# A change to a kernel

A Trainium2 kernel in Tile. Each change is traced through the code before it is run; then its result is given, and at the end why.

## The inputs

From the reference program:

~~~python
D_MODEL = 1024
BATCH = 1
SEQ = 512
DEPTH = 2
A_HEADS = 16
A_KV_HEADS = 4
A_HEAD_DIM = 64
A_REP = A_HEADS // A_KV_HEADS
IDX_HEADS = 8
IDX_DIM = 64
IDX_TOPK_MAX = 256
Q_BLOCK = 128
A_Q = A_HEADS * A_HEAD_DIM
A_KV = A_KV_HEADS * A_HEAD_DIM
A_IN = A_Q + 2 * A_KV + IDX_HEADS * IDX_DIM + IDX_DIM + IDX_HEADS
A_SPLITS = (A_Q, A_Q + A_KV, A_Q + 2 * A_KV, A_Q + 2 * A_KV + IDX_HEADS * IDX_DIM,
            A_Q + 2 * A_KV + IDX_HEADS * IDX_DIM + IDX_DIM)
B_HEADS = 4
B_DK = D_MODEL // 2 // B_HEADS
B_DV = D_MODEL // B_HEADS
B_GATE_RANK = 16
B_GATE_TAU = 16.0
B_CHUNK = 64
B_QK = B_HEADS * B_DK
B_V = B_HEADS * B_DV
B_IN = 2 * B_QK + 2 * B_V + B_GATE_RANK
B_SPLITS = (B_QK, 2 * B_QK, 2 * B_QK + B_V, 2 * B_QK + 2 * B_V)
D_FF = 4 * D_MODEL
ROPE_THETA = 500000.0
ROT_DIM = A_HEAD_DIM // 4
LN_EPS = 1e-5
RMS_EPS = 1e-6
DN_ALPHA = (2 * DEPTH) ** 0.25
DN_BETA = (8 * DEPTH) ** -0.25
N_A_LAYERS = (DEPTH + 1) // 2
N_B_LAYERS = DEPTH // 2
def setup_inputs(seed: int = 0) -> dict:
    key = jax.random.key(seed)
    ks = jax.random.split(key, 16)
    f32 = jnp.float32
    def nrm(k, shape, fan_in, scale=1.0):
        return jax.random.normal(k, shape, f32) * (scale * fan_in ** -0.5)
    x = jax.random.normal(ks[0], (BATCH, SEQ, D_MODEL), f32)
    positions = jnp.broadcast_to(jnp.arange(SEQ, dtype=jnp.int32), (BATCH, SEQ))
    a_w_in = nrm(ks[1], (N_A_LAYERS, D_MODEL, A_IN), D_MODEL)
    a_w_o = nrm(ks[2], (N_A_LAYERS, A_Q, D_MODEL), A_Q, DN_BETA)
    b_w_in = nrm(ks[3], (N_B_LAYERS, D_MODEL, B_IN), D_MODEL)
    b_w_a2 = nrm(ks[4], (N_B_LAYERS, B_GATE_RANK, B_QK), B_GATE_RANK)
    b_b_a = 0.1 * jax.random.normal(ks[5], (N_B_LAYERS, B_QK), f32)
    b_g_norm = 1.0 + 0.02 * jax.random.normal(ks[6], (N_B_LAYERS, B_DV), f32)
    b_w_o = nrm(ks[7], (N_B_LAYERS, B_V, D_MODEL), B_V, DN_BETA)
    ln_mix_g = 1.0 + 0.02 * jax.random.normal(ks[8], (DEPTH, D_MODEL), f32)
    ln_mix_b = 0.02 * jax.random.normal(ks[9], (DEPTH, D_MODEL), f32)
    mlp_w_up = nrm(ks[10], (DEPTH, D_MODEL, D_FF), D_MODEL)
    mlp_w_down = nrm(ks[11], (DEPTH, D_FF, D_MODEL), D_FF, DN_BETA)
    ln_mlp_g = 1.0 + 0.02 * jax.random.normal(ks[12], (DEPTH, D_MODEL), f32)
    ln_mlp_b = 0.02 * jax.random.normal(ks[13], (DEPTH, D_MODEL), f32)
    return {'x': x, 'positions': positions, 'a_w_in': a_w_in, 'a_w_o': a_w_o,
            'b_w_in': b_w_in, 'b_w_a2': b_w_a2, 'b_b_a': b_b_a, 'b_g_norm': b_g_norm, 'b_w_o': b_w_o,
            'ln_mix_g': ln_mix_g, 'ln_mix_b': ln_mix_b, 'mlp_w_up': mlp_w_up, 'mlp_w_down': mlp_w_down,
            'ln_mlp_g': ln_mlp_g, 'ln_mlp_b': ln_mlp_b}
def setup_inputs(seed=0):
    import zlib
    import numpy as np
    out = dict(_drawn_inputs(seed))
    spreads = {}
    factors = {'b_b_a': 5.9, 'b_g_norm': 8.0}
    for name, (base, spread) in spreads.items():
        noise = np.random.default_rng([zlib.crc32(name.encode()), seed]).standard_normal(out[name].shape)
        drawn = base * np.exp(spread * noise) if base else spread * noise
        out[name] = __import__('jax').numpy.asarray(drawn.astype(out[name].dtype))
    for name, factor in factors.items():
        out[name] = (out[name] * factor).astype(out[name].dtype)
    return out
~~~

## The kernel

This version passes the check below. Parts that the changes do not touch are left out, as marked.

~~~python
from contextlib import ExitStack
import concourse.bass as bass
import concourse.tile as tile
from concourse import mybir
F32 = mybir.dt.float32
F32R = mybir.dt.float32r
I32 = mybir.dt.int32
U8 = mybir.dt.uint8
AF = mybir.ActivationFunctionType
OP = mybir.AluOpType
PSUM = bass.MemoryType.PSUM
P = 128
SEQ = 512
NT = SEQ // P
DM = 1024
KT = DM // P
DEPTH = 2
DFF = 4 * DM
ALPHA = float((2 * DEPTH) ** 0.25)
LN_EPS = 1e-5
RMS_EPS = 1e-6
A_H, A_KV, A_D = 16, 4, 64
IDX_H = 8
TOP_K = min(256, SEQ // 4)
C_K = A_H * A_D
C_V = C_K + A_KV * A_D
C_IQ = C_V + A_KV * A_D
# ... lines 28 to 30 left out
B_H, B_DK, B_DV = 4, 128, 256
RANK = 16
TAU = 16.0
LEVELS = [64, 32, 16, 8, 4, 2, 1]
NEG_MASKED = -3.0e38
NEG_TAKEN = -3.4e38
NEG_SPLIT = -3.2e38
# ... lines 38 to 43 stand in the diff
    p = np.arange(P)[:, None]
    f = np.arange(P)[None, :]
    inv = (500000.0 ** (-np.arange(0, 16, 2, dtype=np.float64) / 16.0)).astype(np.float32)
    parts = [
        ("ident", np.eye(P)),
        ("cmin", np.where(f <= p, 3.4e38, NEG_MASKED)),
        ("cbias", np.where(f <= p, 0.0, -BIG)),
        ("reset", np.broadcast_to((np.arange(SEQ)[None, :] % P) > 0, (P, SEQ))),
        ("inv", np.broadcast_to(inv, (P, 8))),
    ]
    off = 0
    for name, a in parts:
        _CF[name] = (off, a.shape[1])
        off += a.shape[1]
    cf = np.concatenate([a.astype(np.float32) for _, a in parts], axis=1)
    cu = np.stack([((p // (2 * h)) == (f // (2 * h))) & (p % (2 * h) < h) & (f % (2 * h) >= h) for h in LEVELS], axis=1)
    return np.ascontiguousarray(cf), np.ascontiguousarray(cu.reshape(P, -1).astype(np.float32))
def row_bcast(ap, n):
    return bass.AP(tensor=ap.tensor, offset=ap.offset, ap=[[0, P], [1, n]])
class Trunk:
    def __init__(self, tc, es):
        self.tc, self.nc = tc, tc.nc
        self.const = es.enter_context(tc.tile_pool(name="const", bufs=1))
        self.small = es.enter_context(tc.tile_pool(name="small", bufs=4))
        self.raw_p = es.enter_context(tc.tile_pool(name="raw", bufs=RAW_BUFS))
# ... lines 69 to 80 stand in the diff
            nc.sync.dma_start(raw[:, :nk, :n],
                              w[r0:r0 + nk * P, c0:c0 + n].rearrange("(k p) c -> p k c", p=P))
            for u in range(nk // 2):
                hi = self.w_p.tile([P, 2, 512], F32R, name="w_hi")
# ... lines 85 to 101 stand in the diff
        mmul(out, lhs[0], rhs[1], start=False, stop=False)
        mmul(out, lhs[1], rhs[0], start=False, stop=last)
    def natural(self, units, t, c0, n):
        ps = self.mm.tile([P, 512], F32, name="ps")
        tok = slice(t * P, (t + 1) * P)
        for k in range(KT):
            w = units[(k // 4, k % 4)]
            self.mm3(ps[:, :n], (self.XT[:, 0, k, tok], self.XT[:, 1, k, tok]),
                     (w[0][:, c0:c0 + n], w[1][:, c0:c0 + n]), k == 0, k == KT - 1)
        return ps
    def featmajor(self, units, c0, m, tok0, ntok):
        ps = self.mm.tile([P, 512], F32, name="ps")
        tok = slice(tok0, tok0 + ntok)
# ... lines 115 to 119 left out
    def to_xt(self, src, t):
        nc = self.nc
        tok = slice(t * P, (t + 1) * P)
        for half in range(2):
            tps = self.tp.tile([P, 4, P], F32, name="tps")
            for j in range(4):
                k = half * 4 + j
                nc.tensor.transpose(tps[:, j, :], src[:, k * P:(k + 1) * P], self.ident)
            ks = slice(half * 4, half * 4 + 4)
            nc.scalar.copy(self.XT[:, 0, ks, tok], tps)
            nc.vector.tensor_sub(self.XT[:, 1, ks, tok], tps, self.XT[:, 0, ks, tok].bitcast(F32))
    def newton(self, r, v, n=1):
        nc = self.nc
        shape = [P, r.shape[1]]
        for _ in range(n):
            t = self.small.tile(shape, F32, name="nt")
            nc.vector.tensor_mul(t, r, r)
            nc.vector.tensor_mul(t, t, v)
            nc.vector.tensor_scalar(t, t, -0.5, 1.5, op0=OP.mult, op1=OP.add)
            nc.vector.tensor_mul(r, r, t)
    def rsqrt(self, v):
        nc = self.nc
        shape = [P, v.shape[1]]
        s = self.small.tile(shape, F32, name="rs")
        r = self.small.tile(shape, F32, name="rr")
# ... lines 145 to 148 left out
    def rsqrt_bits(self, v):
        nc = self.nc
        shape = [P, v.shape[1]]
        i = self.small.tile(shape, I32, name="ri")
        r = self.small.tile(shape, F32, name="rr")
        nc.vector.tensor_scalar(i, v.bitcast(I32), 1, None, op0=OP.logical_shift_right)
        nc.vector.tensor_scalar(r.bitcast(I32), i, -1.0, float(0x5F3759DF), op0=OP.mult, op1=OP.add)
        self.newton(r, v, 3)
        return r
    def layer_norm(self, y, g, b, dst):
        nc = self.nc
        stats = self.small.tile([P, 2, 6], F32, name="stats")
        mv = self.small.tile([P, 2], F32, name="mv")
        for i in range(2):
            nc.vector.bn_stats(stats[:, i, :], y[:, i * 512:(i + 1) * 512])
        nc.vector.bn_aggr(mv, stats)
        ve = self.small.tile([P, 1], F32, name="ve")
        nc.vector.tensor_scalar_add(ve, mv[:, 1:2], LN_EPS)
        r = self.rsqrt(ve)
        nc.vector.scalar_tensor_tensor(y, y, mv[:, 0:1], g, op0=OP.subtract, op1=OP.mult)
        nc.vector.scalar_tensor_tensor(dst, y, r, b, op0=OP.mult, op1=OP.add)
    def ln_params(self, pool, g, b):
        gb = pool.tile([P, 2, DM], F32, name="lngb")
# ... lines 172 to 191 stand in the diff
        with tc.tile_pool(name="gb", bufs=1) as gb_p, tc.tile_pool(name="h", bufs=8) as h_p, \
                tc.tile_pool(name="mt", bufs=2) as mt:
            gb = self.ln_params(gb_p, ln_g, ln_b)
            hidden = {}
            def evac_up(ps, hT, a, n):
# ... lines 197 to 199 left out
                nc.vector.scalar_tensor_tensor(h2[:, :n], ps[:, :n], 0.0, r[:, :n], op0=OP.max, op1=OP.mult)
                nc.scalar.copy(hT[:, 0, a:a + n], h2[:, :n])
                nc.vector.tensor_sub(hT[:, 1, a:a + n], h2[:, :n], hT[:, 0, a:a + n].bitcast(F32))
            def up(g):
                u = self.next_panel()
                hs = [h_p.tile([P, 2, SEQ], F32R, name="hT") for _ in range(4)]
# ... lines 206 to 208 left out
                        ps = self.featmajor(u, f * P, P, a, step)
                        evac_up(ps, hs[f], a, step)
                hidden[g] = hs
            def down(g):
                u = self.next_panel()
# ... lines 214 to 220 stand in the diff
                        for k in range(4):
                            self.mm3(ps, (hs[k][:, 0, tok], hs[k][:, 1, tok]), u[(half, k)], k == 0, k == 3)
                        if g == 0:
                            nc.vector.scalar_tensor_tensor(y[:, cs], y[:, cs], ALPHA, ps, op0=OP.mult, op1=OP.add)
                        else:
                            nc.vector.tensor_add(y[:, cs], y[:, cs], ps)
                    if g == G - 1:
                        self.layer_norm(y, gb[:, 0, :], gb[:, 1, :], y)
                        if out is None:
                            self.to_xt(y, t)
# ... lines 231 to 236 left out
            down(G - 1)
    def rotary_tables(self, positions, inv):
        nc = self.nc
        with self.tc.tile_pool(name="rot", bufs=1) as rp:
            cnt = [0]
# ... lines 242 to 253 stand in the diff
            c2 = round((two_pi - c1) * 2 ** 19) / 2 ** 19
            c3 = two_pi - c1 - c2
            magic = 12582912.0
            def rnd(src, scale, back):
                a, b = T(), T()
                nc.vector.tensor_scalar(a, src, scale, magic, op0=OP.mult, op1=OP.add)
                nc.vector.tensor_scalar(b, a, magic, back, op0=OP.subtract, op1=OP.mult)
                return b
            n = rnd(ang, 1.0 / two_pi, 1.0)
            nh = rnd(n, 1.0 / 4096.0, 4096.0)
            nl = T()
            nc.vector.tensor_sub(nl, n, nh)
            r = ang
            for src, c in ((nh, c1), (nl, c1), (nh, c2), (nl, c2), (n, c3)):
                r2 = T()
                nc.vector.scalar_tensor_tensor(r2, src, -c, r, op0=OP.mult, op1=OP.add)
                r = r2
            lim = 3.1415925
            rc = T()
            nc.vector.tensor_scalar(rc, r, lim, -lim, op0=OP.min, op1=OP.max)
            nc.scalar.activation(self.sin, rc, AF.Sin)
            neg = T()
            nc.vector.tensor_scalar(neg, rc, -1.0, None, op0=OP.mult)
            ra = T()
            nc.vector.tensor_tensor(ra, rc, neg, op=OP.max)
            rb = T()
            nc.vector.tensor_scalar(rb, ra, -1.0, 1.5707963267948966, op0=OP.mult, op1=OP.add)
            nc.scalar.activation(self.cos, rb, AF.Sin)
    def rotate(self, src, dst, t, h):
        nc = self.nc
        c = self.cos[:, t, None, None, :].to_broadcast([P, h, 2, 8])
        s = self.sin[:, t, None, :].to_broadcast([P, h, 8])
        nc.scalar.copy(dst[:, :, 16:64], src[:, :, 16:64])
        a = self.rt.tile([P, 8, 2, 8], F32, name="rot_c")
        b = self.rt.tile([P, 8, 2, 8], F32, name="rot_s")
        nc.vector.tensor_tensor(a[:, :h], src[:, :, 0:16].rearrange("p h (two e) -> p h two e", two=2), c, op=OP.mult)
        nc.vector.tensor_tensor(b[:, :h, 0, :], src[:, :, 8:16], s, op=OP.mult)
        nc.vector.tensor_tensor(b[:, :h, 1, :], src[:, :, 0:8], s, op=OP.mult)
        nc.vector.tensor_sub(dst[:, :, 0:8], a[:, :h, 0, :], b[:, :h, 0, :])
        nc.vector.tensor_add(dst[:, :, 8:16], a[:, :h, 1, :], b[:, :h, 1, :])
    def split_heads(self, nat, h):
        nc = self.nc
        hl = self.rt.tile([P, 8, P], F32R, name="hl")
        nc.scalar.copy(hl[:, :h, 0:64], nat)
        nc.vector.tensor_sub(hl[:, :h, 64:128], nat, hl[:, :h, 0:64].bitcast(F32))
        return hl
    def stack_q(self, src, t, h, dst):
        nc = self.nc
        nat = self.rt.tile([P, 8, 64], F32, name="nat")
        self.rotate(src.rearrange("p (h d) -> p h d", d=64), nat[:, :h, :], t, h)
        hl = self.split_heads(nat[:, :h, :], h)
        for a in range(0, h, 4):
            m = min(4, h - a)
            tps = self.tp.tile([P, 4, P], F32R, name="tps")
            for j in range(m):
                nc.tensor.transpose(tps[:, j, :], hl[:, a + j, :], self.ident_r)
            nc.scalar.copy(dst[:, a:a + m, :], tps[:, :m, :].bitcast(F32))
    def stack_k(self, src, t, h, dst):
        nc = self.nc
        nat = self.rt.tile([P, 8, 64], F32, name="nat")
        self.rotate(src.rearrange("p (h d) -> p h d", d=64), nat[:, :h, :], t, h)
        hl = self.rt.tile([P, 8, P], F32R, name="hl").rearrange("p (h c) (r d) -> p h c r d", c=2, r=2)
        n2 = nat[:, :h, None, :].to_broadcast([P, h, 2, 64])
        nc.scalar.copy(hl[:, :h, 0], n2)
        nc.vector.tensor_sub(hl[:, :h, 1], n2, hl[:, :h, 0].bitcast(F32))
        for a in range(0, h, 2):
            m = min(2, h - a)
            tps = self.tp.tile([P, 4, P], F32R, name="tps")
            for j in range(m):
                for c in range(2):
# ... lines 324 to 333 stand in the diff
            sc = [None] + [ap.tile([P, (b + 1) * P], F32, name=f"sc{b}") for b in range(1, NT)]
            with tc.tile_pool(name="idx", bufs=1) as ip, tc.tile_pool(name="idt", bufs=2) as it:
                iqT = ip.tile([P, NT - 1, IDX_H, P], F32R, name="iqT")
                ikT = ip.tile([P, 2, SEQ], F32R, name="ikT")
# ... lines 338 to 343 stand in the diff
                        self.stack_q(ps[:, 0:192], t, 3, iqT[:, t - 1, 5:8, :])
                        nc.vector.tensor_scalar(iw[:, t, :], ps[:, 256:264], IDX_H ** -0.5, A_D ** -0.5,
                                                op0=OP.mult, op1=OP.mult)
                    else:
                        ps = self.natural(u, t, 192, 64)
                        self.stack_k(ps[:, 0:64], t, 1, ikT[:, None, :, t * P:(t + 1) * P])
                u = self.next_panel()
                for t in range(1, NT):
                    ps = self.natural(u, t, 0, 320)
                    self.stack_q(ps[:, 0:320], t, 5, iqT[:, t - 1, 0:5, :])
                for b in range(1, NT):
                    W = (b + 1) * P
                    for h in range(IDX_H):
                        ps = self.mm.tile([P, 512], F32, name="ps")
                        nc.tensor.matmul(ps[:, :W], iqT[:, b - 1, h, :], ikT[:, 0, :W], start=True, stop=False)
                        nc.tensor.matmul(ps[:, :W], iqT[:, b - 1, h, :], ikT[:, 1, :W], start=False, stop=True)
                        r = it.tile([P, 512], F32, name="r")
                        nc.scalar.activation(r[:, :W], ps[:, :W], AF.Relu)
                        if h == 0:
                            nc.vector.tensor_scalar(sc[b], r[:, :W], iw[:, b, h:h + 1], None, op0=OP.mult)
                        else:
                            nc.vector.scalar_tensor_tensor(sc[b], r[:, :W], iw[:, b, h:h + 1], sc[b],
                                                           op0=OP.mult, op1=OP.add)
                    nc.vector.tensor_tensor(sc[b][:, W - P:], sc[b][:, W - P:], self.cmin, op=OP.min)
            def top_k():
                for b in range(1, NT):
                    for i in range(TOP_K // 8):
# ... lines 371 to 373 left out
                        if i == TOP_K // 8 - 1:
                            nc.vector.tensor_scalar(sc[b], sc[b], NEG_SPLIT, -BIG, op0=OP.is_ge, op1=OP.mult)
                        if i % 4 == 3:
                            yield
            def logits(b, g):
                W = (b + 1) * P
                mb = self.cbias if b == 0 else sc[b]
                pr = pp.tile([P, 4, 512], F32, name="pr")
                mx = self.small.tile([P, 4], F32, name="mx")
# ... lines 383 to 390 stand in the diff
                    nc.scalar.activation(pr[:, j, :W], pr[:, j, :W], AF.Exp, bias=mx[:, j:j + 1], scale=-1.0)
                return pr
            def values(b, g, pr, on):
                pTs = []
                for kb in range(b + 1):
                    tps = self.tp.tile([P, 4, P], F32, name="tps")
                    for j in range(4):
                        nc.tensor.transpose(tps[:, j, :], pr[:, j, kb * P:(kb + 1) * P], self.ident)
                    pT = ptp.tile([P, 4, P], F32, name="pT")
                    if kb % 2:
                        nc.vector.tensor_copy(pT, tps)
                    else:
                        nc.scalar.copy(pT, tps)
                    pTs.append(pT)
                po = self.mm.tile([P, 512], F32, name="ps")
# ... lines 406 to 411 left out
                nc.vector.tensor_tensor(on[:, g * 256:(g + 1) * 256].rearrange("p (j d) -> p j d", d=64),
                                        po[:, :, 0:64], rc[:, :, None].to_broadcast([P, 4, 64]), op=OP.mult)
            def blocks():
                steps = [(b, g) for b in range(NT) for g in range(A_KV)]
                on = None
                for i, (b, g) in enumerate(steps):
                    pr = logits(b, g) if i == 0 else ahead
                    if i + 1 < len(steps):
                        ahead = logits(*steps[i + 1])
                    if g == 0:
                        on = op_.tile([P, DM], F32, name="on")
                    values(b, g, pr, on)
                    if g == A_KV - 1:
                        self.to_xt(on, b)
                    yield
            with tc.tile_pool(name="p", bufs=2) as pp, tc.tile_pool(name="pT", bufs=6) as ptp, \
                    tc.tile_pool(name="on", bufs=1) as op_:
                tk, bl = top_k(), blocks()
                u = self.next_panel()
                for t in range(NT):
                    ps = self.natural(u, t, 0, 512)
# ... lines 433 to 456 stand in the diff
            bT = gp.tile([P, B_H, SEQ], F32, name="gb")
            S = gp.tile([P, B_H, B_DV], F32, name="S")
# ... lines 459 to 465 stand in the diff
            nc.vector.tensor_sub(ll, low_raw, lh.bitcast(F32))
            ps = self.mm.tile([P, 512], F32, name="ps")
            for k in range(KT):
                self.mm3(ps[:RANK, :], (lh[:, k, :], ll[:, k, :]), (self.XT[:, 0, k, :], self.XT[:, 1, k, :]),
                         k == 0, k == KT - 1)
            aT = gp.tile([RANK, SEQ], F32, name="aT")
            nc.scalar.copy(aT, ps[:RANK, :])
            zs = gate.rearrange("p t d -> p (t d)")
            for h in range(B_H):
                ps = self.mm.tile([P, 512], F32, name="ps")
                nc.tensor.matmul(ps, wa2[:, h * P:(h + 1) * P], aT, start=True, stop=True)
                nc.vector.tensor_scalar(zs[:, h * SEQ:(h + 1) * SEQ], ps, ba[:, h:h + 1], 0.0, op0=OP.add, op1=OP.min)
                nc.scalar.activation(bT[:, h, :], ps, AF.Abs, bias=ba[:, h:h + 1])
                nc.scalar.activation(bT[:, h, :], bT[:, h, :], AF.Exp, scale=-1.0)
            nc.scalar.activation(bT, bT, AF.Ln, bias=1.0)
            for h in range(B_H):
                nc.vector.tensor_sub(bT[:, h, :], zs[:, h * SEQ:(h + 1) * SEQ], bT[:, h, :])
                nc.vector.tensor_tensor_scan(bT[:, h, :], self.reset, bT[:, h, :], 0.0, op0=OP.mult, op1=OP.add)
            u = self.next_panel()
            for h in range(B_H):
                ps = self.featmajor(u, h * P, P, 0, SEQ)
                nc.scalar.copy(kT[:, h, :], ps)
            u = self.next_panel()
            for h in range(B_H):
                ps = self.featmajor(u, h * P, P, 0, SEQ)
                nc.scalar.activation(qT[:, h, :], ps, AF.Copy, scale=B_DK ** -0.5)
# ... lines 492 to 520 stand in the diff
                eb = gt.tile([P, B_H, P], F32, name="eb", bufs=1)
# ... lines 522 to 528 stand in the diff
                    nc.tensor.matmul(o[h], AT[c][:, h, :], vh[h], start=True, stop=c == 0)
# ... lines 530 to 548 stand in the diff
                            for j in range(2):
                                h = 2 * a + j
# ... lines 551 to 559 stand in the diff
                for h in range(B_H):
# ... lines 561 to 590 stand in the diff
    x, out = x[0], out[0]
    wa, wao = a_w_in[0], a_w_o[0]
    wb, wbo = b_w_in[0], b_w_o[0]
    def panel(w, c0, n):
        return [(w, 0, 4, c0, n), (w, 4 * P, 4, c0, n)]
# ... lines 596 to 603 left out
    with ExitStack() as es:
        T = Trunk(tc, es)
        T.panels = ([panel(wa, 1856, 264), panel(wa, C_IQ, 320), panel(wa, C_K, 512), panel(wa, 0, 512),
                     panel(wa, 512, 512), panel(wao, 0, 512), panel(wao, 512, 512)] + mlp_panels(0)
                    + [panel(wb, 1024, 512), panel(wb, 512, 512), panel(wb, 0, 512), panel(wb, 1536, 512),
# ... lines 609 to 641 stand in the diff
            nc.gpsimd.dma_start(low_raw, wb[:, 3072:3088].rearrange("(k p) c -> p k c", p=P))
            wa2 = gc.tile([RANK, 512], F32, name="wa2")
            nc.gpsimd.dma_start(wa2, b_w_a2[0])
            ba = gc.tile([P, B_H], F32, name="ba")
            nc.gpsimd.dma_start(ba, b_b_a[0].rearrange("(h p) -> p h", p=P))
# ... lines 647 to 654 stand in the diff
def kernel(**inputs):
    import numpy as _np
    import concourse.bacc as _bacc
    import concourse.tile as _tile
    from concourse import mybir as _mybir
# ... lines 660 to 662 left out
    def add(name, a):
        arrays[f"in_{name}_dram"] = a
        args.append(nc.dram_tensor(f"in_{name}_dram", a.shape, _mybir.dt.from_np(a.dtype), kind="ExternalInput").ap())
    for name in _INS:
        add(name, _np.ascontiguousarray(inputs[name]))
    cf, cu = _consts()
    add("const_tables", cf)
    add("const_masks", cu)
    args.append(nc.dram_tensor("out_0_dram", (1, SEQ, DM), F32, kind="ExternalOutput").ap())
# ... lines 672 to 675 left out
~~~

## The check

Each version is built for the chip and then run in the instruction-level simulator with its race detector on. The run must end, and the outputs must be finite and agree with the reference within bounds. A version can fail by a data race, a semaphore race, a deadlock, NaN or inf, wrong values, a read of memory that it has not written, or a refusal by the build. The simulator fills memory that was never written with NaN and refuses most reads of bytes that still belong to an earlier tile. Tile gives a tile its slot at its first write; tiles of one tag take their slots in the order in which the code first writes them, while other ready work may be reordered; a deadlock over slots is found when the kernel is built.

## Change 1, to the kernel above

~~~diff
--- before.py
+++ after.py
@@ -38,6 +38,7 @@
 BIG = 1.0e30
 W_BUFS = 6
 RAW_BUFS = 2
+POOL_SPLIT = (1, 2, 3, 4)
 _CF = {}
 def _consts():
     import numpy as np
@@ -69,12 +70,14 @@
         self.w_p = es.enter_context(tc.tile_pool(name="w", bufs=W_BUFS))
         self.mm = es.enter_context(tc.tile_pool(name="mm", bufs=6, space=PSUM))
         self.tp = es.enter_context(tc.tile_pool(name="tp", bufs=2, space=PSUM))
-        self.lo_eng = self.nc.vector
+        self.big = es.enter_context(tc.tile_pool(name="big", bufs=4))
         self.panels = []
         self.loaded = []
         self.taken = 0
-    def _load(self, specs):
-        nc = self.nc
+    def _load(self, i):
+        nc = self.nc
+        specs = self.panels[i]
+        lo_eng = nc.gpsimd if i in POOL_SPLIT else nc.vector
         units = {}
         for ci, (w, r0, nk, c0, n) in enumerate(specs):
             raw = self.raw_p.tile([P, 4, 512], F32, name="raw")
@@ -85,17 +88,22 @@
                 lo = self.w_p.tile([P, 2, 512], F32R, name="w_lo")
                 src = raw[:, 2 * u:2 * u + 2, :n]
                 nc.scalar.copy(hi[:, :, :n], src)
-                self.lo_eng.tensor_sub(lo[:, :, :n], src, hi[:, :, :n].bitcast(F32))
+                lo_eng.tensor_sub(lo[:, :, :n], src, hi[:, :, :n].bitcast(F32))
                 for j in range(2):
                     units[(ci, 2 * u + j)] = (hi[:, j, :n], lo[:, j, :n])
         return units
+    def prefetch(self, n):
+        while len(self.loaded) < min(len(self.panels), n):
+            self.loaded.append(self._load(len(self.loaded)))
     def next_panel(self, ahead=1):
-        while len(self.loaded) < min(len(self.panels), self.taken + 1 + ahead):
-            self.loaded.append(self._load(self.panels[len(self.loaded)]))
+        self.prefetch(self.taken + 1 + ahead)
         u = self.loaded[self.taken]
         self.loaded[self.taken] = None
         self.taken += 1
         return u
+    def token_tiles(self):
+        pair = [self.big.tile([P, 2, DM], F32, name="big") for _ in range(NT // 2)]
+        return [pair[t // 2][:, t % 2, :] for t in range(NT)]
     def mm3(self, out, lhs, rhs, first, last):
         mmul = self.nc.tensor.matmul
         mmul(out, lhs[0], rhs[0], start=first, stop=False)
@@ -172,20 +180,20 @@
         self.nc.gpsimd.dma_start(gb[:, 0, :], row_bcast(g, DM))
         self.nc.gpsimd.dma_start(gb[:, 1, :], row_bcast(b, DM))
         return gb
-    def out_product(self, g, b):
-        nc = self.nc
+    def out_first(self, u, t):
+        y = self.xn[t][:, :512]
+        ps = self.natural(u, t, 0, 512)
+        self.nc.vector.scalar_tensor_tensor(y, y, ALPHA, ps, op0=OP.mult, op1=OP.add)
+    def out_second(self, g, b):
         with self.tc.tile_pool(name="gb", bufs=1) as gb_p:
             gb = self.ln_params(gb_p, g, b)
-            for n in range(2):
-                u = self.next_panel()
-                cs = slice(n * 512, (n + 1) * 512)
-                for t in range(NT):
-                    ps = self.natural(u, t, 0, 512)
-                    y = self.xn[:, t, :]
-                    nc.vector.scalar_tensor_tensor(y[:, cs], y[:, cs], ALPHA, ps, op0=OP.mult, op1=OP.add)
-                    if n == 1:
-                        self.layer_norm(y, gb[:, 0, :], gb[:, 1, :], y)
-                        self.to_xt(y, t)
+            u = self.next_panel()
+            for t in range(NT):
+                y = self.xn[t]
+                ps = self.natural(u, t, 0, 512)
+                self.nc.vector.scalar_tensor_tensor(y[:, 512:], y[:, 512:], ALPHA, ps, op0=OP.mult, op1=OP.add)
+                self.layer_norm(y, gb[:, 0, :], gb[:, 1, :], y)
+                self.to_xt(y, t)
     def mlp(self, ln_g, ln_b, out):
         nc, tc = self.nc, self.tc
         G = DFF // 512
@@ -214,7 +222,7 @@
                 hs = hidden.pop(g)
                 for t in range(NT):
                     tok = slice(t * P, (t + 1) * P)
-                    y = self.xn[:, t, :]
+                    y = self.xn[t]
                     for half in range(2):
                         cs = slice(half * 512, (half + 1) * 512)
                         ps = self.mm.tile([P, 512], F32, name="ps")
@@ -242,12 +250,14 @@
             def T(dt=F32):
                 cnt[0] += 1
                 return rp.tile([P, NT, 8], dt, name=f"rot{cnt[0]}")
-            pos_i = rp.tile([P, NT], I32, name="pos_i")
-            pos_f = rp.tile([P, NT], F32, name="pos_f")
-            nc.gpsimd.dma_start(pos_i, positions.rearrange("o (t p) -> p (o t)", p=P))
+            pos_i = rp.tile([NT, P], I32, name="pos_i")
+            pos_f = rp.tile([NT, P], F32, name="pos_f")
+            nc.gpsimd.dma_start(pos_i, positions.rearrange("o (t p) -> (o t) p", p=P))
             nc.vector.tensor_copy(pos_f, pos_i)
+            tps = self.tp.tile([P, 4, P], F32, name="tps")
+            nc.tensor.transpose(tps[:, 0, :NT], pos_f, self.ident[:NT, :NT])
             ang = T()
-            nc.vector.tensor_tensor(ang, pos_f[:, :, None].to_broadcast([P, NT, 8]),
+            nc.vector.tensor_tensor(ang, tps[:, 0, :NT, None].to_broadcast([P, NT, 8]),
                                     inv[:, None, :].to_broadcast([P, NT, 8]), op=OP.mult)
             two_pi = 6.283185307179586
             c1 = 6.28125
@@ -324,10 +334,10 @@
                     nc.tensor.transpose(tps[:, 2 * j + c, :],
                                         hl[:, a + j, c].rearrange("p r d -> p (r d)"), self.ident_r)
             nc.scalar.copy(dst[:, a:a + m], tps[:, :2 * m, :].bitcast(F32).rearrange("p (h c) s -> p h c s", c=2))
-    def attention(self):
+    def attention(self, x, xs):
         nc, tc = self.nc, self.tc
         with tc.tile_pool(name="att", bufs=1) as ap, tc.tile_pool(name="rt", bufs=2) as self.rt:
-            qT = ap.tile([P, NT, A_H, P], F32R, name="qT")
+            qT = [self.big.tile([P, A_H, P], F32R, name="big") for _ in range(NT)]
             kT = ap.tile([P, A_KV, 2, SEQ], F32R, name="kT")
             vn = ap.tile([P, NT, A_KV, 65], F32, name="vn")
             nc.vector.memset(vn[:, :, :, 64:65], 1.0)
@@ -338,6 +348,7 @@
                 iw = ip.tile([P, NT, IDX_H], F32, name="iw")
                 u = self.next_panel()
                 for t in range(NT):
+                    self.to_xt(xs[t], t)
                     if t > 0:
                         ps = self.natural(u, t, 0, 264)
                         self.stack_k(ps[:, 192:256], t, 1, ikT[:, None, :, t * P:(t + 1) * P])
@@ -383,8 +394,8 @@
                 for j in range(4):
                     h = g * 4 + j
                     ps = self.mm.tile([P, 512], F32, name="ps")
-                    nc.tensor.matmul(ps[:, :W], qT[:, b, h, :], kT[:, g, 0, :W], start=True, stop=False)
-                    nc.tensor.matmul(ps[:, :W], qT[:, b, h, :], kT[:, g, 1, :W], start=False, stop=True)
+                    nc.tensor.matmul(ps[:, :W], qT[b][:, h, :], kT[:, g, 0, :W], start=True, stop=False)
+                    nc.tensor.matmul(ps[:, :W], qT[b][:, h, :], kT[:, g, 1, :W], start=False, stop=True)
                     nc.vector.tensor_tensor_reduce(out=pr[:, j, :W], in0=ps[:, :W], in1=mb[:, :W],
                                                    scale=-(A_D ** -0.5), scalar=3.0e38, op0=OP.add, op1=OP.min,
                                                    accum_out=mx[:, j:j + 1])
@@ -433,24 +444,35 @@
                     nc.scalar.copy(vn[:, t, :, 0:64], ps[:, 256:512].rearrange("p (h d) -> p h d", d=64))
                     self.stack_k(ps[:, 0:256], t, A_KV, kT[:, :, :, t * P:(t + 1) * P])
                     next(tk, None)
-                for n in range(2):
-                    u = self.next_panel()
-                    for t in range(NT):
-                        ps = self.natural(u, t, 0, 512)
-                        self.stack_q(ps, t, 8, qT[:, t, n * 8:(n + 1) * 8, :])
-                        next(tk, None)
-                        if n == 1:
+                u = self.next_panel()
+                for t in range(NT):
+                    ps = self.natural(u, t, 0, 512)
+                    self.stack_q(ps, t, 8, qT[t][:, 0:8, :])
+                    next(tk)
+                u = self.next_panel()
+                for t in range(NT):
+                    ps = self.natural(u, t, 0, 512)
+                    self.stack_q(ps, t, 8, qT[t][:, 8:16, :])
+                    next(tk)
+                    if t == 0 or t == 2:
+                        for _ in range(A_KV):
                             next(bl)
-                            next(bl)
-                for _ in tk:
-                    pass
-                for _ in bl:
-                    pass
+                wu = self.next_panel()
+                for _ in range(A_KV):
+                    next(bl)
+                self.load_residual(x)
+                for t in range(NT):
+                    next(bl)
+                    self.out_first(wu, t)
+    def load_residual(self, x):
+        self.xn = self.token_tiles()
+        for t in range(NT):
+            self.nc.sync.dma_start(self.xn[t], x[t * P:(t + 1) * P, :])
     def gla(self, low_raw, wa2, ba, gn, masks):
         nc, tc = self.nc, self.tc
         IT = 1.0 / TAU
         with tc.tile_pool(name="gla", bufs=1) as gp, tc.tile_pool(name="glt", bufs=2) as gt:
-            v = gp.tile([P, NT, DM], F32, name="v")
+            v = self.token_tiles()
             gate = gp.tile([P, NT, DM], F32, name="gate")
             qT = gp.tile([P, B_H, SEQ], F32, name="gq")
             kT = gp.tile([P, B_H, SEQ], F32, name="gk")
@@ -459,7 +481,7 @@
             u = self.next_panel()
             for t in range(NT):
                 ps = self.natural(u, t, 0, 512)
-                nc.scalar.copy(v[:, t, 0:512], ps)
+                nc.scalar.copy(v[t][:, 0:512], ps)
             lh = gp.tile([P, KT, RANK], F32R, name="low_hi")
             ll = gp.tile([P, KT, RANK], F32R, name="low_lo")
             nc.scalar.copy(lh, low_raw)
@@ -492,29 +514,34 @@
             AT = [gp.tile([P, B_H, P], F32, name=f"AT{c}") for c in range(NT)]
             def halves(x, i, s):
                 return x.rearrange("p h (n two s) -> p h n two s", two=2, s=s)[:, :, :, i, :]
-            def intra():
-                for c in range(NT):
-                    cs = slice(c * P, (c + 1) * P)
-                    b, q, k = bT[:, :, cs], qT[:, :, cs], kT[:, :, cs]
-                    ps = self.mm.tile([P, 512], F32, name="ps").rearrange("p (h s) -> p h s", s=P)
+            work = [(c, li) for c in range(NT) for li in range(-1, len(LEVELS))]
+            ready = {}
+            def prepare(c, li):
+                if li < 0:
+                    return
+                H, cs = LEVELS[li], slice(c * P, (c + 1) * P)
+                b, q, k = bT[:, :, cs], qT[:, :, cs], kT[:, :, cs]
+                E = gt.tile([P, B_H, P], F32, name="E", bufs=4)
+                left, right = halves(b, 0, H), halves(b, 1, H)
+                bm = left[:, :, :, H - 1:H].to_broadcast([P, B_H, P // (2 * H), H])
+                nc.gpsimd.tensor_tensor(halves(E, 0, H), bm, left, op=OP.subtract)
+                nc.gpsimd.tensor_tensor(halves(E, 1, H), right, bm, op=OP.subtract)
+                nc.scalar.activation(E, E, AF.Exp, scale=IT)
+                nc.vector.tensor_mul(halves(E, 0, H), halves(E, 0, H), halves(k, 0, H))
+                nc.vector.tensor_mul(halves(E, 1, H), halves(E, 1, H), halves(q, 1, H))
+                ready[c, li] = E
+            def apply(c, li):
+                cs = slice(c * P, (c + 1) * P)
+                ps = self.mm.tile([P, 512], F32, name="ps").rearrange("p (h s) -> p h s", s=P)
+                if li < 0:
                     for h in range(B_H):
-                        nc.tensor.matmul(ps[:, h, :], k[:, h, :], q[:, h, :], start=True, stop=True)
+                        nc.tensor.matmul(ps[:, h, :], kT[:, h, cs], qT[:, h, cs], start=True, stop=True)
                     nc.vector.tensor_tensor(AT[c], ps, self.ident[:, None, :].to_broadcast([P, B_H, P]), op=OP.mult)
-                    yield
-                    for li, H in enumerate(LEVELS):
-                        E = gt.tile([P, B_H, P], F32, name="E")
-                        left, right = halves(b, 0, H), halves(b, 1, H)
-                        bm = left[:, :, :, H - 1:H].to_broadcast([P, B_H, P // (2 * H), H])
-                        nc.gpsimd.tensor_tensor(halves(E, 0, H), bm, left, op=OP.subtract)
-                        nc.gpsimd.tensor_tensor(halves(E, 1, H), right, bm, op=OP.subtract)
-                        nc.scalar.activation(E, E, AF.Exp, scale=IT)
-                        nc.vector.tensor_mul(halves(E, 0, H), halves(E, 0, H), halves(k, 0, H))
-                        nc.vector.tensor_mul(halves(E, 1, H), halves(E, 1, H), halves(q, 1, H))
-                        ps = self.mm.tile([P, 512], F32, name="ps").rearrange("p (h s) -> p h s", s=P)
-                        for h in range(B_H):
-                            nc.tensor.matmul(ps[:, h, :], E[:, h, :], E[:, h, :], start=True, stop=True)
-                        nc.vector.copy_predicated(AT[c], masks[:, li, None, :].to_broadcast([P, B_H, P]), ps)
-                        yield
+                    return
+                E = ready.pop((c, li))
+                for h in range(B_H):
+                    nc.tensor.matmul(ps[:, h, :], E[:, h, :], E[:, h, :], start=True, stop=True)
+                nc.vector.copy_predicated(AT[c], masks[:, li, None, :].to_broadcast([P, B_H, P]), ps)
             def chunk_out(c):
                 cs = slice(c * P, (c + 1) * P)
                 b, q, k = bT[:, :, cs], qT[:, :, cs], kT[:, :, cs]
@@ -522,7 +549,7 @@
                 nc.scalar.activation(eb, b, AF.Exp, scale=IT)
                 o_ps = [self.mm.tile([P, 512], F32, name="ps") for _ in range(2)]
                 o = [o_ps[h // 2][:, (h % 2) * B_DV:(h % 2 + 1) * B_DV] for h in range(B_H)]
-                vh = [v[:, c, h * B_DV:(h + 1) * B_DV] for h in range(B_H)]
+                vh = [v[c][:, h * B_DV:(h + 1) * B_DV] for h in range(B_H)]
                 if c > 0:
                     nc.vector.tensor_mul(q, q, eb)
                 for h in range(B_H):
@@ -530,19 +557,18 @@
                     if c > 0:
                         nc.tensor.matmul(o[h], q[:, h, :], S[:, h, :], start=False, stop=True)
                 if c < NT - 1:
-                    kd = gt.tile([P, B_H, P], F32, name="E")
+                    kd = gt.tile([P, B_H, P], F32, name="E", bufs=4)
                     nc.vector.tensor_tensor(kd, b[:, :, P - 1:P].to_broadcast([P, B_H, P]), b, op=OP.subtract)
                     nc.scalar.activation(kd, kd, AF.Exp, scale=IT)
                     nc.vector.tensor_mul(kd, kd, k)
                     tps = self.tp.tile([P, B_H, P], F32, name="tps")
                     for h in range(B_H):
                         nc.tensor.transpose(tps[:, h, :], kd[:, h, :], self.ident)
-                    kdn = gt.tile([P, B_H, P], F32, name="kdn", bufs=1)
-                    nc.scalar.copy(kdn, tps)
+                    nc.scalar.copy(k, tps)
                     for a in range(2):
                         ds = self.mm.tile([P, 512], F32, name="ps").rearrange("p (h e) -> p h e", e=B_DV)
                         for j in range(2):
-                            nc.tensor.matmul(ds[:, j, :], kdn[:, 2 * a + j, :], vh[2 * a + j], start=True, stop=True)
+                            nc.tensor.matmul(ds[:, j, :], k[:, 2 * a + j, :], vh[2 * a + j], start=True, stop=True)
                         if c == 0:
                             nc.scalar.copy(S[:, 2 * a:2 * a + 2, :], ds)
                         else:
@@ -551,9 +577,9 @@
                                 nc.vector.scalar_tensor_tensor(S[:, h, :], S[:, h, :], eb[:, h, P - 1:P], ds[:, j, :],
                                                                op0=OP.mult, op1=OP.add)
                 ss = self.small.tile([P, B_H], F32, name="ss")
-                junk = gt.tile([P, B_DV], F32, name="junk", bufs=1)
+                junk = gt.tile([P, 512], F32, name="th")
                 for h in range(B_H):
-                    nc.scalar.activation(junk, o[h], AF.Square, accum_out=ss[:, h:h + 1])
+                    nc.scalar.activation(junk[:, :B_DV], o[h], AF.Square, accum_out=ss[:, h:h + 1])
                 nc.vector.tensor_scalar(ss, ss, 1.0 / B_DV, RMS_EPS, op0=OP.mult, op1=OP.add)
                 r = self.rsqrt_bits(ss)
                 y = gate[:, c, :]
@@ -561,30 +587,38 @@
                     yh = y[:, h * B_DV:(h + 1) * B_DV]
                     nc.vector.scalar_tensor_tensor(yh, o[h], r[:, h:h + 1], yh, op0=OP.mult, op1=OP.mult)
                 self.to_xt(y, c)
-            levels = intra()
-            def more(n):
-                for _ in range(n):
-                    next(levels, None)
+            done = [0]
+            def around(n, tile_work):
+                todo = work[done[0]:done[0] + n]
+                done[0] += len(todo)
+                for w in todo:
+                    prepare(*w)
+                tile_work()
+                for w in todo:
+                    apply(*w)
             u = self.next_panel()
             for t in range(NT):
-                ps = self.natural(u, t, 0, 512)
-                nc.scalar.copy(v[:, t, 512:], ps)
-                more(3)
+                def value_tile():
+                    ps = self.natural(u, t, 0, 512)
+                    nc.scalar.copy(v[t][:, 512:], ps)
+                around(3, value_tile)
             for n in range(2):
                 u = self.next_panel()
                 for t in range(NT):
-                    ps = self.natural(u, t, 0, 512)
-                    th = gt.tile([P, 512], F32, name="th")
-                    nc.scalar.activation(th, ps, AF.Tanh, scale=0.5)
-                    gs = gate[:, t, n * 512:(n + 1) * 512]
-                    nc.vector.scalar_tensor_tensor(gs, th, 1.0, ps, op0=OP.add, op1=OP.mult)
-                    g2 = gs.rearrange("p (h e) -> p h e", e=B_DV)
-                    nc.gpsimd.tensor_tensor(g2, g2, gn[:, None, :].to_broadcast([P, 2, B_DV]), op=OP.mult)
-                    more(3)
+                    def gate_tile():
+                        ps = self.natural(u, t, 0, 512)
+                        th = gt.tile([P, 512], F32, name="th")
+                        nc.scalar.activation(th, ps, AF.Tanh, scale=0.5)
+                        gs = gate[:, t, n * 512:(n + 1) * 512]
+                        nc.vector.scalar_tensor_tensor(gs, th, 1.0, ps, op0=OP.add, op1=OP.mult)
+                        g2 = gs.rearrange("p (h e) -> p h e", e=B_DV)
+                        nc.gpsimd.tensor_tensor(g2, g2, gn[:, None, :].to_broadcast([P, 2, B_DV]), op=OP.mult)
+                    around(3, gate_tile)
                     if n == 1:
-                        if t == NT - 1:
-                            more(32)
                         chunk_out(t)
+            u = self.next_panel()
+            for t in range(NT):
+                self.out_first(u, t)
 def trunk_kernel(tc, x, positions, a_w_in, a_w_o, b_w_in, b_w_a2, b_b_a, b_g_norm, b_w_o,
                  ln_mix_g, ln_mix_b, mlp_w_up, mlp_w_down, ln_mlp_g, ln_mlp_b, cf, cu, out):
     nc = tc.nc
@@ -609,33 +643,25 @@
                        panel(wb, 2048, 512), panel(wb, 2560, 512), panel(wbo, 0, 512), panel(wbo, 512, 512)]
                     + mlp_panels(1))
         T.XT = T.const.tile([P, 2, KT, SEQ], F32R, name="XT")
-        with tc.tile_pool(name="xin", bufs=1) as xp:
-            xs = xp.tile([P, NT, DM], F32, name="xs")
-            for t in range(NT):
-                nc.sync.dma_start(xs[:, t, :], x[t * P:(t + 1) * P, :])
-            cft = T.const.tile([P, cf.shape[1]], F32, name="cft")
-            nc.gpsimd.dma_start(cft, cf)
-            cut = T.const.tile([P, len(LEVELS), P], U8, name="cut")
-            cum = xp.tile([P, len(LEVELS), P], F32, name="cum")
-            nc.gpsimd.dma_start(cum, cu.rearrange("p (l s) -> p l s", s=P))
-            nc.vector.tensor_copy(cut, cum)
-            def cslice(name):
-                o, n = _CF[name]
-                return cft[:, o:o + n]
-            T.ident, T.cmin, T.cbias, T.reset = (cslice(n) for n in ("ident", "cmin", "cbias", "reset"))
-            T.ident_r = T.const.tile([P, P], F32R, name="ident_r")
-            nc.vector.tensor_copy(T.ident_r, T.ident)
-            T.sin = T.const.tile([P, NT, 8], F32, name="sin")
-            T.cos = T.const.tile([P, NT, 8], F32, name="cos")
-            T.rotary_tables(positions, cslice("inv"))
-            for t in range(NT):
-                T.to_xt(xs[:, t, :], t)
-        T.attention()
-        T.xn_p = es.enter_context(tc.tile_pool(name="xn", bufs=1))
-        T.xn = T.xn_p.tile([P, NT, DM], F32, name="xn")
-        for t in range(NT):
-            nc.sync.dma_start(T.xn[:, t, :], x[t * P:(t + 1) * P, :])
-        T.out_product(ln_mix_g[0], ln_mix_b[0])
+        cft = T.const.tile([P, cf.shape[1]], F32, name="cft")
+        def cslice(name):
+            o, n = _CF[name]
+            return cft[:, o:o + n]
+        T.ident, T.cmin, T.cbias, T.reset = (cslice(n) for n in ("ident", "cmin", "cbias", "reset"))
+        T.ident_r = T.const.tile([P, P], F32R, name="ident_r")
+        T.sin = T.const.tile([P, NT, 8], F32, name="sin")
+        T.cos = T.const.tile([P, NT, 8], F32, name="cos")
+        xs = T.token_tiles()
+        nc.sync.dma_start(T.ident, cf[:, 0:P])
+        nc.sync.dma_start(xs[0], x[0:P, :])
+        T.prefetch(1)
+        for t in range(1, NT):
+            nc.sync.dma_start(xs[t], x[t * P:(t + 1) * P, :])
+        nc.gpsimd.dma_start(cft[:, P:], cf[:, P:])
+        nc.vector.tensor_copy(T.ident_r, T.ident)
+        T.rotary_tables(positions, cslice("inv"))
+        T.attention(x, xs)
+        T.out_second(ln_mix_g[0], ln_mix_b[0])
         T.mlp(ln_mlp_g[0], ln_mlp_b[0], None)
         with tc.tile_pool(name="glc", bufs=1) as gc:
             low_raw = gc.tile([P, KT, RANK], F32, name="low_raw")
@@ -647,8 +673,13 @@
             gn = gc.tile([P, B_DV], F32, name="gn")
             nc.gpsimd.dma_start(gn, row_bcast(b_g_norm[0], B_DV))
             nc.scalar.mul(gn, gn, 0.5)
-            T.gla(low_raw, wa2, ba, gn, cut)
-        T.out_product(ln_mix_g[1], ln_mix_b[1])
+            masks = gc.tile([P, len(LEVELS), P], U8, name="masks")
+            with tc.tile_pool(name="glm", bufs=1) as gm:
+                mf = gm.tile([P, len(LEVELS), P], F32, name="mf")
+                nc.gpsimd.dma_start(mf, cu.rearrange("p (l s) -> p l s", s=P))
+                nc.vector.tensor_copy(masks, mf)
+            T.gla(low_raw, wa2, ba, gn, masks)
+        T.out_second(ln_mix_g[1], ln_mix_b[1])
         T.mlp(ln_mlp_g[1], ln_mlp_b[1], out)
 _INS = ['x', 'positions', 'a_w_in', 'a_w_o', 'b_w_in', 'b_w_a2', 'b_b_a', 'b_g_norm', 'b_w_o',
         'ln_mix_g', 'ln_mix_b', 'mlp_w_up', 'mlp_w_down', 'ln_mlp_g', 'ln_mlp_b']
~~~

### Trace

1. The diff, hunk by hunk.
   - `POOL_SPLIT` is new. `_load` takes an index and picks GpSimd or VectorE for `lo`.
   - The pool `big` (4 slots) is new; `prefetch` and `token_tiles` are new.
   - `out_product` is split into `out_first` and `out_second`. `self.xn` becomes a list of views.
   - Positions are loaded as [4,128] and turned by a PE transpose into a `tps` bank.
   - `qT` becomes four `big` tiles. `to_xt(xs[t], t)` moves into the first index loop.
   - The `tk` and `bl` steps are re-timed. `load_residual` and the first output half move inside attention.
   - In gla, `v` goes to `big`, `intra` becomes `prepare`/`apply`, tag `E` gets 4 slots, `kdn` becomes an overwrite of `k`, and `junk` takes tag `th`.
   - The top level reorders the constant loads, drops `xin` and `xn`, and loads the masks just before gla.

2. `_load`. For panels 1 to 4, does `lo_eng.tensor_sub` keep legal operands? `raw`, `hi` and `lo` are all SBUF tiles. The skill page on PSUM bars GpSimd only from PSUM, so nothing here breaks that rule. `T.panels` is assigned before `T.prefetch(1)`, and the indices come from `len(self.loaded)`, so no panel is skipped or doubled.

3. Startup. `T.ident` is columns 0 to 127 of `cft` (the first part, width 128), written by `nc.sync.dma_start(T.ident, cf[:, 0:P])`. The other 776 columns come from `cft[:, P:]`. Every later slice (`cmin`, `cbias`, `reset`, `inv`) lies in those two ranges. `ident_r` is copied after the ident load. `_consts()` fills `_CF` in the entry function.

4. Positions. `pos_f` is [4,128] and the identity is `self.ident[:NT, :NT]`, [4,4]; the result is `pos_f.T`, [128,4], in `tps[:, 0, :NT]`. Column t, partition p holds position t*128+p, as before. The reader is VectorE with one PSUM and one SBUF input, which the one-PSUM-input limit allows. Only written columns are read.

5. Slots of `big`. Each shape is 8192 bytes: 2*1024*4 and 16*128*4. First writes run xs pair 0, pair 1, qT[0] to qT[3], xn pair 0, pair 1, then v pair 0, pair 1.
   - qT[2] and qT[3] need the xs slots. The last xs reads are `self.to_xt(xs[t], t)` in the first index loop, well ahead in the code and independent of qT.
   - The xn pairs need two slots. qT[0] and qT[1] have their last reads in logits(0,3) and logits(1,3), both before `load_residual`.
   - v then takes the qT[2] and qT[3] slots while xn lives on. No cycle appears.

6. Is XT ready when the first panel is used? At t=0 `to_xt(xs[0], 0)` precedes `natural(u, 0, 192, 64)`; at t=3 likewise. Each `natural` reads only its own `tok`, so the loop is complete per tile.

7. `tk` count. TOP_K is 128, giving 16 rounds and 4 yields per block, over b=1..3: 12 yields. Calls: 4 in the KV loop, 4 in the first q loop, 4 in the second. Plain `next(tk)` therefore never meets exhaustion. sc[1] is final after the KV loop, sc[2] after the first q loop, and sc[3] after t=3 of the second; the final scaling stands before its yield.

8. `bl` runs 16 steps, with logits one step ahead.
   - At t=0, steps 0 to 3 reach logits(1,0). It reads heads 0 to 3 of qT[1], written in the first q loop, and sc[1], which is final.
   - At t=2, steps 4 to 7 read the upper heads of qT[1], written at t=1, and reach logits(2,0) with sc[2] final.
   - After the loop, steps 8 to 11 reach logits(3,0) with sc[3] final.
   - The last loop makes steps 12 to 15. The total is 4+4+4+4 = 16, each ending at a yield, so none raises.

9. Does an early `to_xt(on, b)` destroy an input? Block 0 overwrites tok 0 at t=0, after the second q panel's `natural(u, 0, ...)`, its last reader. Block 1 does so at t=2, after t=1 was read. Block 2 comes after the loop. `out_first(wu, 3)` follows the fourth `next(bl)`, whose step 15 runs `to_xt(on, 3)`. The panel taken as `wu` is `panel(wao, 0, 512)`, the sixth; `out_second` takes the seventh.

10. Weight slots around `wu`. Two panels want 8 units against 6 slots, so the last two units of the seventh wait for `wu`'s release. That needs out_first(3), which needs xn and XT. The xn loads depend on finished qT reads, not on those units. This closes without a cycle.

11. gla work list: 32 items, three per `around`. After four value tiles 12 are done, after the first gate panel 24, then 27, 30, 32, 32. chunk_out(0) runs at 27, when chunks 0 to 2 are complete; chunk_out(3) runs after all 32. A trip prepares at most three E tiles against 4 slots and applies all before chunk_out asks for `kd`. Item -1 writes AT[c] before the predicated copies of that chunk. The closures are called inside their own iteration, so t and u are current.

12. `nc.scalar.copy(k, tps)` overwrites chunk c of kT. Are there later readers? All items of chunk c are applied, and `kd` was multiplied by `k` before the transpose. The following matmuls read `k[:, 2 * a + j, :]` as the transposed decayed keys, shape [128,128], as `kdn` was. bT is untouched. For `junk`, tag `th` has two slots and only the 256 columns written matter.

13. Ending of gla. `out_first(u, t)` uses the wbo first half, and `self.xn` still holds the MLP's result. XT tok t was written by chunk_out(t). v[c] has both halves by then, and gate tile t has both halves at n==1.

14. Space in gla, in bytes.
    - const 32768+3616+512+256 = 37152; small about 1536 (a few of its tags are unprinted); raw 16384; w 49152; big 32768. Sum 136992.
    - glc 512+2048+32+1024+896 = 4512.
    - gp 16384+3*8192+4096+1024+2048+8192 = 56320.
    - gt 8192+2048+4096 = 14336.
    - Total 212160 against 208 KiB = 212992: 832 left. The old version comes to 211136, so growth is 1024. It fits, narrowly.

15. Space elsewhere. MLP: 136992 + 8192 + 32768 + about 8192 = 186144. Attention's last phase: 136992 + 39488 + 32768 = 209248 with the index pools closed, 896 less than before because the masks left const. Both fit.

16. Weighing. No ordering, count or slot fault has appeared. The riskiest new access is the overwrite of `k` in chunk_out, closed by the work list reaching 27 of 32 before chunk_out(0). The remaining doubt is the 832-byte margin in gla, which an unprinted reservation could eat; a build refusal would then come first. The forecast is a pass.

Verdict before the run: it passes the check (chance of passing: 85 in 100).

### Result

The version passed the check.

## Why change 1 passed

A near version was refused by the build:

~~~text
ValueError: Not enough space for pool "glt" with 19 kb per partition, max_allocated=0 in MemoryType.SB. There was 14.65625 kb per partition left
  Pool allocated at kernel.py:474
  line 705, in kernel: trunk_kernel(tc, *args)
  line 639, in trunk_kernel: with ExitStack() as es:
~~~

From that version to this one:

~~~diff
--- before.py
+++ after.py
@@ -558,5 +558,5 @@
                         nc.tensor.matmul(o[h], q[:, h, :], S[:, h, :], start=False, stop=True)
                 if c < NT - 1:
-                    kd = gt.tile([P, B_H, P], F32, name="kd", bufs=1)
+                    kd = gt.tile([P, B_H, P], F32, name="E", bufs=4)
                     nc.vector.tensor_tensor(kd, b[:, :, P - 1:P].to_broadcast([P, B_H, P]), b, op=OP.subtract)
                     nc.scalar.activation(kd, kd, AF.Exp, scale=IT)
@@ -565,10 +565,9 @@
                     for h in range(B_H):
                         nc.tensor.transpose(tps[:, h, :], kd[:, h, :], self.ident)
-                    kdn = gt.tile([P, B_H, P], F32, name="kdn", bufs=1)
-                    nc.scalar.copy(kdn, tps)
+                    nc.scalar.copy(k, tps)
                     for a in range(2):
                         ds = self.mm.tile([P, 512], F32, name="ps").rearrange("p (h e) -> p h e", e=B_DV)
                         for j in range(2):
-                            nc.tensor.matmul(ds[:, j, :], kdn[:, 2 * a + j, :], vh[2 * a + j], start=True, stop=True)
+                            nc.tensor.matmul(ds[:, j, :], k[:, 2 * a + j, :], vh[2 * a + j], start=True, stop=True)
                         if c == 0:
                             nc.scalar.copy(S[:, 2 * a:2 * a + 2, :], ds)
@@ -579,7 +578,7 @@
                                                                op0=OP.mult, op1=OP.add)
                 ss = self.small.tile([P, B_H], F32, name="ss")
-                junk = gt.tile([P, B_DV], F32, name="junk", bufs=1)
+                junk = gt.tile([P, 512], F32, name="th")
                 for h in range(B_H):
-                    nc.scalar.activation(junk, o[h], AF.Square, accum_out=ss[:, h:h + 1])
+                    nc.scalar.activation(junk[:, :B_DV], o[h], AF.Square, accum_out=ss[:, h:h + 1])
                 nc.vector.tensor_scalar(ss, ss, 1.0 / B_DV, RMS_EPS, op0=OP.mult, op1=OP.add)
                 r = self.rsqrt_bits(ss)
~~~

Space in gla decided it. In the near version the printed tags of `glt` are `E` 4*2048 = 8192, `eb` 2048, `th` 2*2048 = 4096, `kd` 2048, `kdn` 2048 and `junk` 1024: 19456 bytes, the message's 19 kb. It reports 14.65625 kb left, 15008 bytes.

This version puts `kd` under `name="E", bufs=4`, writes the transposed keys over `k`, and gives `junk` the tag `th`. That removes 5120 bytes and leaves 14336, or 672 spare. At least 4448 had to go. Keeping `junk` would need 15360, and keeping `kd` or `kdn` 16384, so all three reuses are needed (these mixtures not run).

The rule comes from the message: a pool must fit in what is left per partition. The code supplies the sizes.

The reuse itself holds. `done[0]` is 27 when chunk_out(0) runs, so chunk 0's eight items are applied, and `nc.vector.tensor_mul(kd, kd, k)` reads `k` before `nc.scalar.copy(k, tps)`. A trip's E tiles, at most three, are consumed by `apply` before `kd` is needed. `junk` fits in `th`'s 512 columns.

On a chip. No chip run of this version is shown, and a pass in the simulator leaves that open.

The trace in hindsight. Step 14 decided it, with step 12 showing the reuse harmless. Step 14's "832 left" is false: the message leaves 15008 bytes before `glt`, and 15008 - 14336 = 672. The 160-byte gap lies in what stands before `glt`, or in the limit taken as exactly 208 KiB; the trace's `small` at "about 1536" was a guess over left-out tags. Its totals 212160 and 211136 rest on the same guess, though their difference of 1024 stands. Step 16 repeats the 832.

Step 15's MLP and attention totals rest on the same guess, and the MLP one also on left-out tags of `mt`. The other counts (12 yields, 16 block steps, 27 of 32 items) recount correctly.

The pass settles the open doubt, an unprinted reservation in gla: the pool fits. No second fault was named.

To carry over. When pools grow close to the partition limit, add up every tag as slots times bytes and see which tags were merged. For each merge, check that the reused bytes have had their last read before the new write.
